# A change to a kernel

A Trainium2 kernel in raw Bass. Each change is traced through the code before it is run; then its result is given, and at the end why.

## The inputs

From the reference program:

~~~python
D_MODEL = 1024
BATCH = 1
SEQ = 1024
DEPTH = 1
DEC_BATCH = 1
DEC_SEQ = 32
PAST_LEN = 2048
CHUNK = 64
D_MIX = D_MODEL
D_MLSTM = D_MIX // 2
N_MLSTM_HEADS = 4
DH = D_MLSTM // N_MLSTM_HEADS
D_POOL = D_MIX - D_MLSTM
POOL_WINDOWS = (2, 4, 8, 16)
N_POOL_GROUPS = len(POOL_WINDOWS)
D_POOL_GROUP = D_POOL // N_POOL_GROUPS
POOL_STATE = max(POOL_WINDOWS) - 1
D_IN = 4 * D_MLSTM + 2 * N_MLSTM_HEADS + D_POOL
N_EXPERT_GROUPS = 4
EXPERTS_PER_GROUP = 4
N_EXPERTS = N_EXPERT_GROUPS * EXPERTS_PER_GROUP
TOP_K_INNER = 2
D_EXPERT = 512
EPS = 1e-6
M_INIT = -1e30
kernel_name = "hymba_mlstm_multipool_hiermoe_stream_step"
_drawn_inputs = setup_inputs
def setup_inputs(seed: int = 0) -> dict:
    key = jax.random.key(seed)
    ks = jax.random.split(key, 24)
    f32 = jnp.float32
    H = N_MLSTM_HEADS
    def nrm(k, shape, scale):
        return jax.random.normal(k, shape, f32) * scale
    b_gates = jnp.concatenate([nrm(ks[8], (DEPTH, H), 0.1),
                               jnp.linspace(3.0, 6.0, H, dtype=f32)[None, :] + nrm(ks[9], (DEPTH, H), 0.1)], axis=-1)
    return {
        'x_prompt': nrm(ks[0], (BATCH, SEQ, D_MODEL), 1.0),
        'x_sample': nrm(ks[1], (DEC_BATCH, DEC_SEQ, D_MODEL), 1.0),
        'state_mlstm_C': nrm(ks[2], (DEPTH, DEC_BATCH, H, DH, DH), 0.05),
        'state_mlstm_n': nrm(ks[3], (DEPTH, DEC_BATCH, H, DH), 0.05),
        'state_mlstm_m': nrm(ks[4], (DEPTH, DEC_BATCH, H), 1.0),
        'cache_pool': nrm(ks[5], (DEPTH, DEC_BATCH, POOL_STATE, D_POOL), 1.0),
        'norm1_g': 1.0 + nrm(ks[6], (DEPTH, D_MODEL), 0.02),
        'w_in': nrm(ks[7], (DEPTH, D_MODEL, D_IN), D_MODEL ** -0.5),
        'b_gates': b_gates,
        'mh_norm_g': 1.0 + nrm(ks[10], (DEPTH, D_MLSTM), 0.02),
        'pool_w': nrm(ks[11], (DEPTH, N_POOL_GROUPS, D_POOL_GROUP, D_POOL_GROUP), D_POOL_GROUP ** -0.5),
        'pool_scale': 1.0 + nrm(ks[12], (DEPTH, D_POOL), 0.1),
        'w_out': nrm(ks[13], (DEPTH, D_MIX, D_MODEL), D_MIX ** -0.5),
        'norm2_g': 1.0 + nrm(ks[14], (DEPTH, D_MODEL), 0.02),
        'w_router_group': nrm(ks[15], (DEPTH, D_MODEL, N_EXPERT_GROUPS), D_MODEL ** -0.5),
        'b_router_group': nrm(ks[16], (DEPTH, N_EXPERT_GROUPS), 0.01),
        'w_router_expert': nrm(ks[17], (DEPTH, D_MODEL, N_EXPERTS), D_MODEL ** -0.5),
        'b_router_expert': nrm(ks[18], (DEPTH, N_EXPERTS), 0.01),
        'w_gate': nrm(ks[19], (DEPTH, N_EXPERTS, D_MODEL, D_EXPERT), D_MODEL ** -0.5),
        'w_up': nrm(ks[20], (DEPTH, N_EXPERTS, D_MODEL, D_EXPERT), D_MODEL ** -0.5),
        'w_down': nrm(ks[21], (DEPTH, N_EXPERTS, D_EXPERT, D_MODEL), D_EXPERT ** -0.5),
        'norm_f_g': 1.0 + nrm(ks[22], (D_MODEL,), 0.02),
    }
def setup_inputs(seed=0):
    import zlib
    import numpy as np
    out = dict(_drawn_inputs(seed))
    spreads = {}
    factors = {'mh_norm_g': 3.517,
     'b_router_group': 5.02,
     'b_router_expert': 25.015,
     'norm_f_g': 8.017,
     'norm2_g': 3.296}
    for name, (base, spread) in spreads.items():
        noise = np.random.default_rng([zlib.crc32(name.encode()), seed]).standard_normal(out[name].shape)
        drawn = base * np.exp(spread * noise) if base else spread * noise
        out[name] = jnp.asarray(drawn.astype(out[name].dtype))
    for name, factor in factors.items():
        out[name] = (out[name] * factor).astype(out[name].dtype)
    return out
~~~

## The kernel

This version passes the check below. Parts that the changes do not touch are left out, as marked.

~~~python
import concourse.bass as bass
from concourse import mybir
from contextlib import ExitStack
def hymba_step(nc, x_prompt, x_sample, state_C, state_n, state_m, cache_pool, norm1_g, w_in, b_gates,
               mh_norm_g, pool_w, pool_scale, w_out, norm2_g, w_rg, b_rg, w_re, b_re,
               w_gate, w_up, w_down, norm_f_g,
               y_prompt, y_sample, C_prompt, n_prompt, m_prompt, pool_prompt,
               C_sample, n_sample, m_sample, pool_sample):
    F32, I32, U32 = mybir.dt.float32, mybir.dt.int32, mybir.dt.uint32
    ALU, ACT, AX = mybir.AluOpType, mybir.ActivationFunctionType, mybir.AxisListType
    P = 128
    D = x_prompt.shape[2]
# ... lines 13 to 17 left out
    DIN = w_in.shape[2]
    NE, FE = w_gate.shape[1], w_gate.shape[3]
    EG = w_rg.shape[2]
    EPG = NE // EG
    EPS = 1e-6
    M_INIT = -1e30
    KD = D // P
    KF = FE // P
    NT = SEQ // P + 1
    LAST = NT - 1
    ROWS = [P] * (NT - 1) + [DEC]
# ... lines 29 to 44 stand in the diff
    YROWS = -(-NB * BLOCK // P) * P
    ye_d = nc.dram_tensor("ye_d", [YROWS, D], F32).ap()
    ctx = ExitStack()
    with ctx:
        def sb(name, shape, dt=F32):
            return ctx.enter_context(nc.sbuf_tensor(name, shape, dt))
        def sem(name):
            return ctx.enter_context(nc.semaphore(name))
        win = sb("win", [P, KD * DIN])
        win_v = win[:, :].rearrange("p (k n) -> p k n", k=KD)
        wg = win[:, 0:KD * FE].rearrange("p (k f) -> p k f", k=KD)
        wu = win[:, KD * FE:2 * KD * FE].rearrange("p (k f) -> p k f", k=KD)
        wd = win[:, 2 * KD * FE:2 * KD * FE + KF * D].rearrange("p (k d) -> p k d", k=KF)
        wout = sb("wout", [P, KD, D])
        xbuf = sb("xbuf", [P, 4, D])
        xn = sb("xn", [P, D])
        hT = sb("hT", [P, KD, P])
        xn2 = sb("xn2", [P, D])
        h2T = sb("h2T", [P, KD, P])
# ... lines 64 to 75 left out
        mixT = sb("mixT", [P, KD, P])
        Cp = sb("Cp", [P, H, V1])
        Cs = sb("Cs", [P, H, V1])
        wr = sb("wr", [P, KD, NR])
        poolw = sb("poolw", [P, NG, GW])
        ident = sb("ident", [P, P])
# ... lines 82 to 87 left out
        ioi = sb("ioi", [P, 64], I32)
        tokid = sb("tokid", [P, NT], I32)
        ecap = sb("ecap", [P, NE])
        zeros = sb("zeros", [P, TABLE // P], I32)
        epst = sb("epst", [P, 1])
# ... lines 93 to 98 stand in the diff
        mhg = sb("mhg", [P, DM])
        cach = dlt[0:HIST, :, :].rearrange("p n w -> p (n w)")
        hist_s = sb("hist_s", [P, NG, HIST])
        ulast = sb("ulast", [P, 2, NG, HIST])
        uout = xn[0:HIST, :].rearrange("p (a n) -> p a n", a=2)
# ... lines 104 to 118 left out
        oh = sb("oh", [P, NT, 3, NE])
        cnt = sb("cnt", [P, NE])
        slotf = sb("slotf", [P, 2, NT])
        yslot = sb("yslot", [P, 2, NT], I32)
        rowof = sb("rowof", [P, NE])
        slots = sb("slots", [P, 2, NT], I32)
        gates = sb("gates", [P, 2, NT])
        tab = dexp[0:1, :, :].rearrange("p h t -> p (h t)")[:, 0:(NB + 1) * NE].rearrange("p (j e) -> p j e", e=NE)
        tabs = kw[:, :, :].rearrange("p h d -> p (h d)")[:, 0:3 * NE + NE * MAXB]
        tabf = kw[0:1, :, :].rearrange("p h d -> p (h d)")[:, 256:256 + 3 * (NB + 1)]
# ... lines 129 to 145 stand in the diff
        nfg = win[:, 14 * D:15 * D]
        yo = [win[:, (15 + i) * D:(16 + i) * D] for i in range(2)]
        scrap = win[:, 17 * D:18 * D]
        xa = [xn[:, :], xn2[:, :]] + [m[:, :, :].rearrange("p k t -> p (k t)") for m in (hT, h2T, mixT)]
        xa += [xbuf[:, t % 4, :] for t in range(NT - 4, NT)]
        B = [ctx.enter_context(nc.psum_tensor(f"bank{i}", [P, 512], F32)) for i in range(8)]
        def bank(i, rows, a, b):
            return B[i][0:rows, 0:a * b].rearrange("p (a b) -> p a b", a=a)
        x_in = [sem(f"x_in{i}") for i in range(4)]
        names = ["win_v", "win_o", "win_q", "win_k", "win_gu", "wout_in", "g1_in", "ident_ready", "yslot_ready", "small_in", "ids_zeroed", "ye_zeroed",
                 "consts", "pool_step", "act_step", "dve_step",
# ... lines 157 to 160 left out
                 "p_ready", "pt_ready", "kt_done", "kw_ready", "num_done", "upd_done", "nsb_ready",
                 "state_ready", "hv_ready", "hs0", "hm_ready", "hmt2_done", "mixa_ready", "u_done",
                 "u_ready", "dlt_ready", "pm_done", "mixb_ready", "out0_done", "out_done", "x1_ready", "rs20",
                 "xn2_ready", "x1_stored", "h2_stored", "h2T_done", "h2T_ready", "lo_done",
                 "lo_read", "rexp_in", "rexp", "route_ready", "rank_done", "rank_read", "slot_ready",
# ... lines 166 to 181 stand in the diff
        def turn_b(t):
            return 3 - t % 2
# ... lines 184 to 190 stand in the diff
                src = x_prompt[0, t * P:(t + 1) * P, :] if t < LAST else x_sample[0, :, :]
                sp.dma_start(xbuf[0:ROWS[t], t % 4, :], src).then_inc(x_in[t % 4], 16)
            load_x(0)
            w_src = w_in[0, :, :].rearrange("(k p) n -> p k n", p=P)
            for c, name in ((V0, "win_v"), (O0, "win_o"), (Q0, "win_q"), (K0, "win_k")):
# ... lines 196 to 199 left out
            after(sp, "small_in", 16 * SMALL)
            sp.dma_start(wout[:, :, :], w_out[0].rearrange("(k p) n -> p k n", p=P)).then_inc(S["wout_in"], 16)
            after(sp, "consts", 1)
            sp.dma_start(ids_d.rearrange("(p n) a -> p (n a)", p=P), zeros[:, :]).then_inc(S["ids_zeroed"], 16)
            load_x(2)
            load_x(3)
            FH, DHALF = FE // 2, D // 2
            def load_gate_up(e, half):
# ... lines 208 to 214 stand in the diff
                                 "a (k p) d -> p (a k) d", p=P)).then_inc(w_loaded[4 + half], 16)
            FILL = 4
            for t in range(NT):
                R = ROWS[t]
                if t < FILL:
                    yz = ye_d[t * YROWS // FILL:(t + 1) * YROWS // FILL, :].rearrange("r (a b) -> (r a) b", b=P)
                    n = YROWS // FILL * (D // P) // P
                    sp.dma_start(yz.rearrange("(p n) b -> p n b", p=P),
                                 zeros[:, 0:P].bitcast(F32).unsqueeze(1).broadcast_to([P, n, P])).then_inc(S["ye_zeroed"], 16)
                if t == LAST:
                    after(sp, "u_done", NT)
                    for half in range(2):
                        load_gate_up(0, half)
                    for half in range(2):
                        load_down(0, half)
# ... lines 230 to 232 left out
                sp.dma_start(h2_d[t * P:t * P + R, :], xn2[0:R, :]).then_inc(S["h2_stored"], 16)
# ... lines 234 to 246 left out
            sp.dma_start(nfg, norm_f_g.rearrange("(a d) -> a d", a=1).broadcast_to([P, D])).then_inc(back, 16)
# ... lines 248 to 252 left out
            for t in range(NT - 4):
                sp.dma_start(xa[t], x1_d[t * P:(t + 1) * P, :]).then_inc(back, 16)
            after(sp, "table_ready", 1)
            nblocks = sp.value_load(tabi[0:1, 2 * (NB + 1):2 * (NB + 1) + 1], min_val=1, max_val=NB)
            with sp.Fori(2, nblocks + 1) as j:
                e = sp.value_load(tabi[0:1, bass.ds(j - 1, 1)], min_val=0, max_val=NE - 1)
                for half in range(2):
                    sp.wait_ge(gu_done[half], 2 * j)
                    load_gate_up(e, half)
                for half in range(2):
                    sp.wait_ge(*((d0_used, j) if half == 0 else (dn_done, 3 * j)))
                    load_down(e, half)
# ... lines 265 to 275 left out
        def _(pool):
            step = [0]
            def link(ins):
                step[0] += 1
                ins.then_inc(S["pool_step"], 1)
                pool.wait_ge(S["pool_step"], step[0])
            g = nc.gpsimd
            link(g.memset(ident[:, :], 0.0))
            g.affine_select(out=ident[:, :], in_=ident[:, :], compare_op=ALU.not_equal, fill=1.0,
                                 base=0, pattern=[[-1, P]], channel_multiplier=1).then_inc(S["ident_ready"], 1)
# ... lines 286 to 288 left out
            link(g.affine_select(out=ustrict[:, :], in_=ones[:, :], compare_op=ALU.is_gt, fill=0.0,
                                 base=0, pattern=[[1, P]], channel_multiplier=-1))
            link(g.memset(sel[:, :, :], 0.0))
            link(g.affine_select(out=sel[:, :, :], in_=sel[:, :, :], compare_op=ALU.not_equal, fill=1.0,
                                 base=0, pattern=[[1, H], [0, P]], channel_multiplier=-1))
            link(g.memset(HM[:, :], 0.0))
            link(g.memset(Cp[:, :, :], 0.0))
            link(g.memset(m0p[:, :], M_INIT))
            link(g.memset(pad[:, :], 0.0))
            link(g.memset(vaug[:, :, :, DH:V1], 1.0))
# ... lines 299 to 304 stand in the diff
                g.tensor_tensor(pad[:, 1:2], pad[:, 0:1], pad[:, 0:1], ALU.mult).then_inc(carried, 1)
            def pool_mean(t):
                R = ROWS[t]
                cur = ubuf[:, t % 2]
                if t == LAST:
                    after(pool, "hist_ready", 1)
# ... lines 311 to 316 left out
                link(g.tensor_tensor(sA[:, :, 0:R + 14], cur[:, :, 0:R + 14], cur[:, :, 1:R + 15], ALU.add))
                link(g.tensor_tensor(sB[:, 1:, 0:R + 12], sA[:, 1:, 0:R + 12], sA[:, 1:, 2:R + 14], ALU.add))
                link(g.tensor_tensor(sA[:, 2:, 0:R + 8], sB[:, 2:, 0:R + 8], sB[:, 2:, 4:R + 12], ALU.add))
                link(g.tensor_tensor(sB[:, 3:, 0:R], sA[:, 3:, 0:R], sA[:, 3:, 8:R + 8], ALU.add))
                if t > 0:
                    after(pool, "pm_done", t)
                for n, (s, o) in enumerate(((sA, 14), (sB, 12), (sA, 8), (sB, 0))):
                    link(g.tensor_tensor(dlt[:, n, 0:R], s[:, n, o:o + R], inv[:, n, 0:R], ALU.mult))
                if t == 0:
                    for n, (s, o) in enumerate(((sA, 14), (sB, 12), (sA, 8), (sB, 0))):
# ... lines 327 to 330 left out
            def causal(t):
                R = ROWS[t]
                after(pool, "p_ready", t + 1)
                g.affine_select(out=dexp[0:R, :, 0:R], in_=dexp[0:R, :, 0:R], compare_op=ALU.is_ge, fill=0.0,
                                base=0, pattern=[[0, H], [1, R]], channel_multiplier=-1).then_inc(S["pt_ready"], 1)
            def scatter(t):
                R = ROWS[t]
                after(pool, "slot_ready", t + 1)
                for n, name in enumerate(("scat0", "scat1")):
                    g.indirect_dma_start(out=ids_d, out_offset=bass.IndirectOffsetOnAxis(
                        ap=slots[0:R, n, t:t + 1].bitcast(U32), axis=0),
                        in_=tokid[0:R, t:t + 1], in_offset=None).then_inc(S[name], 16)
# ... lines 343 to 345 left out
            for i in range(NT + 2):
                if 1 <= i <= NT:
                    causal(i - 1)
                if i < NT:
# ... lines 350 to 384 stand in the diff
                R = ROWS[t]
                if t >= RING:
                    pool.wait_ge(mixed, 2 * (t - RING + 1))
                for n, dst in enumerate((ya, yb)):
                    g.indirect_dma_start(out=dst[t % RING][0:R, :], out_offset=None, in_=ye_d,
                                         in_offset=bass.IndirectOffsetOnAxis(
                                             ap=yslot[0:R, n, t:t + 1].bitcast(U32), axis=0)
                                         ).then_inc(yrows[n][t % RING], 16)
        @block.scalar
        def _(act):
            step = [0]
            def link(ins):
                step[0] += 1
                ins.then_inc(S["act_step"], 1)
                act.wait_ge(S["act_step"], step[0])
            a = nc.scalar
            def rsqrt_start(src, rows, c, n, scale, done):
                link(a.activation(sm[0:rows, c:c + n], src, ACT.Ln, bias=epst[0:rows, :], scale=scale))
                a.activation(sm[0:rows, c + n:c + 2 * n], sm[0:rows, c:c + n], ACT.Exp, scale=-0.5).then_inc(S[done], 1)
            def norm_in(t):
# ... lines 405 to 409 left out
                rsqrt_start(sm[0:R, 0:1], R, 1, 1, 1.0 / D, "rs0")
            def v_o(t):
                R, b = ROWS[t], t % 2
                after(act, "v_done", t + 1)
                a.activation(vaug[0:R, b, :, 0:DH], bank(turn_a(t), R, H, DH), ACT.Copy).then_inc(S["v_ready"], 1)
# ... lines 415 to 417 left out
                a.activation(sig[0:R, b, :], B[turn_b(t)][0:R, :], ACT.Exp, scale=-1.0).then_inc(S["eo_ready"], 1)
            def decay_matrix(t):
# ... lines 420 to 423 left out
                for h in range(H):
                    last = a.activation(dexp[0:R, h, 0:R], bank(4, R, H, R)[:, h], ACT.Exp, bias=hmt[0:R, h:h + 1])
# ... lines 426 to 431 left out
            def q_k(t):
                R, b = ROWS[t], t % 2
                after(act, "q_done", t + 1)
                a.activation(qT[:, b, :, 0:R], bank(turn_a(t), P, H, R), ACT.Copy).then_inc(S["q_ready"], 1)
                after(act, "k_done", t + 1)
                a.activation(kT[:, b, :, 0:R], bank(turn_b(t), P, H, R), ACT.Copy, scale=DH ** -0.5).then_inc(S["k_ready"], 1)
            def gates_u(t):
# ... lines 439 to 445 left out
                a.activation(ubuf[:, b, :, HIST:HIST + R], bank(turn_a(t), P, NG, R), ACT.Copy).then_inc(S["u_ready"], 1)
# ... lines 447 to 460 left out
            def mix_a(t):
                R = ROWS[t]
                after(act, "hmt2_done", t + 1)
                a.activation(mixT[:, 0:H, 0:R], bank(4, P, H, R), ACT.Copy).then_inc(S["mixa_ready"], 1)
            def norm_2(t):
# ... lines 466 to 471 left out
                rsqrt_start(sm[0:R, 8:9], R, 9, 1, 1.0 / D, "rs20")
            def small(dst, src):
                act.dma_start(dst, src, allow_slow_non_contiguous=True).then_inc(S["small_in"], 16)
            act.dma_start(g1[:, :], norm1_g[0, :].rearrange("(k p) -> p k", p=P), allow_slow_non_contiguous=True).then_inc(S["g1_in"], 16)
            act.preload_act_table_set("natural_log_exp_and_others")
            after(act, "dve_step", 1)
            norm_in(0)
            small(bgt[:, :], b_gates[0:1, :].broadcast_to([P, 2 * H]))
# ... lines 480 to 485 stand in the diff
            small(Cs[:, :, 0:DH], state_C[0, 0].rearrange("h d v -> d h v"))
            small(Cs[:, :, DH:V1], state_n[0, 0:1].rearrange("a h d -> d h a"))
            small(wr[:, :, 0:EG], w_rg[0].rearrange("(k p) n -> p k n", p=P))
            small(wr[:, :, EG:NR], w_re[0].rearrange("(k p) n -> p k n", p=P))
            small(brt[:, 0:EG], b_rg[0:1, :].broadcast_to([P, EG]))
            small(brt[:, EG:NR], b_re[0:1, :].broadcast_to([P, NE]))
            after(act, "consts", 1)
# ... lines 493 to 507 left out
                if i < NT:
                    head_exps(i)
                if 1 <= i <= NT:
                    norm_2(i - 1)
# ... lines 512 to 537 stand in the diff
                c = 8 * (t % 2)
                if t >= 2:
                    act.wait_ge(yo_ready, t - 1)
                link(a.activation(scrap[0:R, :], xa[t][0:R, :], ACT.Square, accum_out=sm[0:R, c:c + 1]))
                link(a.activation(sm[0:R, c + 1:c + 2], sm[0:R, c:c + 1], ACT.Ln, bias=epst[0:R, :], scale=1.0 / D))
                a.activation(sm[0:R, c + 2:c + 3], sm[0:R, c + 1:c + 2], ACT.Exp, scale=-0.5).then_inc(fs0, 1)
        @block.vector
        def _(dve):
            step = [0]
            def link(ins):
                step[0] += 1
                ins.then_inc(S["dve_step"], 1)
                dve.wait_ge(S["dve_step"], step[0])
            v = nc.vector
            def wide(x, shape):
                return x.unsqueeze(2).broadcast_to(shape)
            def newton(rows, ss, y0, c, n, scale):
                t1, t2 = sm[0:rows, c:c + n], sm[0:rows, c + n:c + 2 * n]
                link(v.tensor_scalar(t1, ss, scale, EPS, ALU.mult, ALU.add))
                link(v.tensor_tensor(t2, y0, y0, ALU.mult))
                link(v.tensor_tensor(t2, t2, t1, ALU.mult))
                link(v.tensor_scalar(t2, t2, -0.5, 1.5, ALU.mult, ALU.add))
                link(v.tensor_tensor(t1, t2, y0, ALU.mult))
                return t1
            def norm_x(t):
                R = ROWS[t]
                after(dve, "rs0", t + 1)
                r = newton(R, sm[0:R, 0:1], sm[0:R, 2:3], 3, 1, 1.0 / D)
                after(dve, "xT_done", t)
                v.tensor_scalar(xn[0:R, :], xbuf[0:R, t % 4, :], r, None, ALU.mult).then_inc(S["xn_ready"], 1)
            def h_evac(t):
# ... lines 569 to 571 left out
                for n in range(2):
                    last = v.tensor_tensor(hT[:, 4 * n:4 * n + 4, 0:R], bank(n, P, 4, R),
                                           wide(g1[:, 4 * n:4 * n + 4], [P, 4, R]), ALU.mult)
                last.then_inc(S["hT_ready"], 1)
            def h2_evac(t):
# ... lines 577 to 579 left out
                for n in range(2):
                    last = v.tensor_tensor(h2T[:, 4 * n:4 * n + 4, 0:R], bank(n, P, 4, R),
                                           wide(g2[:, 4 * n:4 * n + 4], [P, 4, R]), ALU.mult)
                last.then_inc(S["h2T_ready"], 1)
            def sigmoid_o(t):
                R, b = ROWS[t], t % 2
                after(dve, "eo_ready", t + 1)
                link(v.tensor_scalar(sig[0:R, b, :], sig[0:R, b, :], 1.0, None, ALU.add))
                link(v.reciprocal(sig[0:R, b, :], sig[0:R, b, :]))
                link(v.tensor_tensor(sig[0:R, b, :], sig[0:R, b, :], mhg[0:R, :], ALU.mult))
            def mix_start(t):
# ... lines 591 to 593 left out
                v.tensor_copy(hmt[0:R, :], B[7][0:R, 0:P]).then_inc(S["hmt_ready"], 1)
                after(dve, "dec_done", t + 1)
                v.tensor_copy(dcy[:, :], B[0][:, 0:H]).then_inc(S["dcy_ready"], 1)
                after(dve, "kt_done", t + 1)
                dve.wait_ge(S["hmt_ready"], t + 1)
                v.tensor_tensor(kw[0:R, :, :], bank(6, R, H, DH), wide(hmt[0:R, 96:96 + H], [R, H, DH]),
# ... lines 600 to 602 left out
                v.tensor_tensor(dexp[0:R, :, 0:R], bank(5, R, H, R), dexp[0:R, :, 0:R], ALU.mult).then_inc(S["p_ready"], 1)
            def logits(t):
                R = ROWS[t]
                after(dve, "lo_done", t + 1)
                v.tensor_tensor(rt[0:R, 0:NR], B[7][0:R, 0:NR], brt[0:R, :], ALU.add).then_inc(S["lo_read"], 1)
                dve.wait_ge(S["lo_read"], t + 1)
            def first_max(R, src, mx, onehot, tmp):
                link(v.tensor_reduce(out=mx, in_=src, axis=AX.X, op=ALU.max))
                link(v.tensor_tensor(tmp, src, mx.broadcast_to([R, 4]), ALU.is_equal))
# ... lines 612 to 614 left out
            def routing(t):
# ... lines 616 to 620 left out
                mg, m1, m2 = rt[0:R, 56:57], rt[0:R, 57:58], rt[0:R, 58:59]
# ... lines 622 to 631 left out
                v.tensor_tensor(rt[0:R, 29:30], m2, m1, ALU.subtract).then_inc(S["rexp_in"], 1)
# ... lines 633 to 635 left out
                v.tensor_tensor(oh[0:R, t, 2, :], oh[0:R, t, 0, :], oh[0:R, t, 1, :], ALU.add).then_inc(S["route_ready"], 1)
# ... lines 637 to 641 left out
            def places(t):
# ... lines 643 to 647 left out
                v.tensor_tensor(cnt[:, :], B[7][:, NE:2 * NE], cnt[:, :], ALU.add).then_inc(S["rank_read"], 1)
# ... lines 649 to 652 left out
            def numerators(t):
# ... lines 654 to 661 left out
                v.tensor_tensor(nsb[0:R, 3:4, :], h3[:, 1:2], isb[0:R, 3:4, :], ALU.add).then_inc(S["nsb_ready"], 1)
                st = Cs if t == LAST else Cp
                for h in range(H):
                    src = B[6][:, 2 * V1:3 * V1] if h == 3 else bank(1, P, 3, V1)[:, h]
                    last = v.scalar_tensor_tensor(out=st[:, h, :], in0=st[:, h, :], scalar=dcy[:, h:h + 1], in1=src,
                                                  op0=ALU.mult, op1=ALU.add)
                last.then_inc(S["state_ready"], 1)
            def gate_logs(t):
# ... lines 670 to 679 left out
                v.tensor_scalar(u, e, 1.0, None, ALU.add).then_inc(S["gu1"], 1)
# ... lines 681 to 688 left out
            def head_out(t):
# ... lines 690 to 696 left out
                v.tensor_tensor(isb[0:R, :, 0:DH], nsb[0:R, :, 0:DH], wide(den, [R, H, DH]), ALU.mult).then_inc(S["hv_ready"], 1)
# ... lines 698 to 702 left out
            def scans(t):
# ... lines 704 to 720 left out
                v.tensor_scalar(dec4[:, :], ident[0:H, 0:H], dec1[:, :], None, ALU.mult).then_inc(S["dec4_ready"], 1)
# ... lines 722 to 727 left out
            def residual(t):
                R = ROWS[t]
                for n, (name, b) in enumerate((("out0_done", turn_a(t)), ("out_done", turn_b(t)))):
                    after(dve, name, t + 1)
                    v.tensor_tensor(xbuf[0:R, t % 4, 512 * n:512 * n + 512], B[b][0:R, :],
                                    xbuf[0:R, t % 4, 512 * n:512 * n + 512], ALU.add).then_inc(S["x1_ready"], 1)
# ... lines 734 to 745 left out
            after(dve, "consts", 1)
            link(v.tensor_copy(iof[:, :], ioi[:, :]))
            link(v.tensor_scalar(ecap[:, :], iof[:, 0:NE], float(CAP), None, ALU.mult))
# ... lines 749 to 751 left out
            after(dve, "small_in", 16 * SMALL)
            for i in range(NT + 2):
# ... lines 754 to 769 left out
                if i == 0:
                    after(dve, "hist_done", 1)
                    v.tensor_copy(hist_s[:, :, :], bank(5, P, NG, HIST)).then_inc(S["hist_ready"], 1)
# ... lines 773 to 783 left out
            for n in range(2):
                last = v.tensor_copy(uout[:, n, :], B[4 + n][0:HIST, :])
            last.then_inc(S["ul_out"], 1)
            NJ = NB + 1
            dve.wait_ge(S["rank_read"], NT)
            nb, ci, bs = (tabs[:, c * NE:(c + 1) * NE] for c in range(3))
            big = tabs[:, 3 * NE:3 * NE + NE * MAXB].rearrange("p (e k) -> p e k", e=NE)
            link(v.tensor_scalar(rt[:, 0:MAXB], iof[:, 0:MAXB], float(BLOCK), None, ALU.mult))
            link(v.tensor_tensor(big, wide(cnt[:, :], [P, NE, MAXB]), rt[:, 0:MAXB].unsqueeze(1).broadcast_to([P, NE, MAXB]), ALU.is_gt))
            link(v.tensor_reduce(out=nb, in_=big, axis=AX.X, op=ALU.add))
            link(v.tensor_scalar(nb[:, 0:1], nb[:, 0:1], 1.0, None, ALU.max))
            link(v.tensor_tensor_scan(ci, ones[:, 0:NE], nb, 0.0, ALU.mult, ALU.add))
            link(v.tensor_tensor(bs, ci, nb, ALU.subtract))
            link(v.scalar_tensor_tensor(out=rowof[:, :], in0=bs, scalar=float(BLOCK), in1=ecap[:, :], op0=ALU.mult, op1=ALU.subtract))
# ... lines 798 to 800 left out
            link(v.tensor_tensor(tab[:, :, :], ci.unsqueeze(1).broadcast_to([1, NJ, NE]), wide(jj, [1, NJ, NE]), ALU.is_le))
            link(v.tensor_reduce(out=ej, in_=tab[:, :, :], axis=AX.X, op=ALU.add))
            link(v.tensor_scalar(ej, ej, float(NE - 1), None, ALU.min))
            link(v.tensor_tensor(tab[:, :, :], iof[0:1, 0:NE].unsqueeze(1).broadcast_to([1, NJ, NE]), wide(ej, [1, NJ, NE]), ALU.is_equal))
            link(v.tensor_tensor(tab[:, :, :], tab[:, :, :], bs.unsqueeze(1).broadcast_to([1, NJ, NE]), ALU.mult))
            link(v.tensor_reduce(out=bj, in_=tab[:, :, :], axis=AX.X, op=ALU.add))
            link(v.tensor_tensor(rj, jj, bj, ALU.subtract))
            link(v.tensor_scalar(rj, rj, float(BLOCK), None, ALU.mult))
            link(v.scalar_tensor_tensor(out=rj, in0=ej, scalar=float(CAP), in1=rj, op0=ALU.mult, op1=ALU.add))
            link(v.tensor_scalar(rj, rj, float(NE * CAP), None, ALU.min))
            link(v.tensor_copy(tabi[:, 0:NJ], ej))
# ... lines 812 to 826 stand in the diff
            link(v.tensor_tensor(slotf[:, :, :], slotf[:, :, :], rt[:, 0:2 * NT].rearrange("p (a t) -> p a t", a=2), ALU.add))
            v.tensor_copy(yslot[:, :, :], slotf[:, :, :]).then_inc(S["yslot_ready"], 1)
            with dve.Fori(1, nblocks + 1) as j:
                for f in range(KF):
# ... lines 831 to 847 stand in the diff
                dve.wait_ge(fs0, t + 1)
                r = newton(R, sm[0:R, c:c + 1], sm[0:R, c + 2:c + 3], c + 3, 1, 1.0 / D)
                if t >= 2:
                    dve.wait_ge(y_out[b], 16 * (t // 2))
                v.scalar_tensor_tensor(out=yo[b][0:R, :], in0=xa[t][0:R, :], scalar=r, in1=nfg[0:R, :],
# ... lines 853 to 860 left out
        def _(pe):
            def mm(out, lhsT, rhs, first=True, last=True):
                return nc.tensor.matmul(out, lhsT, rhs, start=first, stop=last)
            def transposed(b, src, rows, name, n=4, sems=S):
                for k in range(n):
                    ins = nc.tensor.transpose(bank(b, P, n, rows)[:, k], src[:, k * P:(k + 1) * P], ident[0:rows, 0:rows])
# ... lines 867 to 885 left out
            def rows_by(b, t, c, w, name):
                R = ROWS[t]
                for k in range(KD):
                    last = mm(B[b][0:R, 0:w], hT[:, k, 0:R], win_v[:, k, c:c + w], k == 0, k == KD - 1)
                last.then_inc(S[name], 1)
            def cols_by(b, t, c, name):
                R = ROWS[t]
                for n in range(4):
                    for k in range(KD):
                        last = mm(bank(b, P, 4, R)[:, n], win_v[:, k, c + n * P:c + (n + 1) * P], hT[:, k, 0:R],
                                  k == 0, k == KD - 1)
                last.then_inc(S[name], 1)
            def mix_start(t):
# ... lines 899 to 901 left out
                nc.tensor.transpose(B[7][0:R, 0:P], HM[:, 0:R], ident[:, :]).then_inc(S["hmT_done"], 1)
                after(pe, "mixa_ready", t)
                for h in range(H):
                    last = mm(bank(4, R, H, R)[:, h], sel[:, h, 0:R], A4[:, 0:R])
# ... lines 906 to 910 left out
                mm(B[0][:, 0:H], ones[0:H, :], dec4[:, :]).then_inc(S["dec_done"], 1)
# ... lines 912 to 914 left out
                for h in range(H):
                    last = mm(bank(5, R, H, R)[:, h], kT[:, b, h, 0:R], qT[:, b, h, 0:R])
                last.then_inc(S["st_done"], 1)
                after(pe, "state_ready", t)
                for h in range(H):
                    last = nc.tensor.transpose(bank(6, R, H, DH)[:, h], kT[:, b, h, 0:R], ident[:, :])
# ... lines 921 to 974 left out
            def out_of_heads(t):
                R = ROWS[t]
                after(pe, "mixa_ready", t + 1)
                for n, (b, name) in enumerate(((turn_a(t), "out0_done"), (turn_b(t), "out_done"))):
                    for k in range(H):
                        last = mm(B[b][0:R, :], mixT[:, k, 0:R], wout[:, k, 512 * n:512 * n + 512], False, k == H - 1)
                    last.then_inc(S[name], 1)
            def router(t):
# ... lines 983 to 985 left out
                after(pe, "rank_read", t)
                after(pe, "hmt_ready", min(t + 1, NT))
                for k in range(KD):
                    last = mm(B[7][0:R, 0:NR], h2T[:, k, 0:R], wr[:, k, :], k == 0, k == KD - 1)
                last.then_inc(S["lo_done"], 1)
            def ranks(t):
# ... lines 992 to 994 left out
                mm(B[7][0:R, 0:NE], ustrict[0:R, 0:R], oh[0:R, t, 2, :])
                mm(B[7][:, NE:2 * NE], ones[0:R, :], oh[0:R, t, 2, :]).then_inc(S["rank_done"], 1)
            after(pe, "ident_ready", 1)
            x_transposes(0)
            for i in range(NT + 2):
# ... lines 1000 to 1023 left out
                if i == 0:
                    after(pe, "consts", 1)
                    after(pe, "small_in", 16 * SMALL)
                    for n in range(NG):
                        last = nc.tensor.transpose(bank(5, P, NG, HIST)[:, n], cach[:, n * GW:(n + 1) * GW],
                                                   ident[0:HIST, 0:HIST])
# ... lines 1030 to 1046 left out
                    out_of_heads(i - 1)
            after(pe, "ul_ready", 2)
            after(pe, "mixa_ready", NT)
            after(pe, "nsb_ready", NT)
            for n in range(2):
# ... lines 1052 to 1074 stand in the diff
                            pe.wait_ge(w_loaded[f + n], 16 * j)
# ... lines 1076 to 1108 stand in the diff
def kernel(**inputs):
    import numpy as _np
    import concourse.bacc as _bacc
    from concourse import mybir as _mybir
# ... lines 1113 to 1125 left out
    for i, shape in enumerate(shapes):
# ... lines 1127 to 1130 left out
~~~

## The check

Each version is built for the chip and then run in the instruction-level simulator with its race detector on. The run must end, and the outputs must be finite and agree with the reference within bounds. A version can fail by a data race, a semaphore race, a deadlock, NaN or inf, wrong values, a read of memory that it has not written, or a refusal by the build. The simulator fills memory that was never written with NaN and refuses most reads of bytes that still belong to an earlier tile. The race detector takes semaphore waits and drains, with what follows from them, as order. Queue order serves between TensorE's matmuls and transposes, except in the row-tile case below; on another engine it does not order a compute instruction's write after an earlier compute instruction's read, whatever the distance. It also counts as data races, when nothing orders them, two engines on one PSUM bank and 32-partition quadrant, reads included; two matmuls from different row tiles of one tiling mode into one bank and quadrant; and two Pool instructions in which different Q7 cores both read or both write the same 16 partitions, the cores being counted from each operand's start partition. A wait on an engine's compute instruction covers its earlier compute instructions. Most reads of SBUF or PSUM bytes last written under another tensor's name are refused, padding included.

## Change 1, to the kernel above

~~~diff
--- before.py
+++ after.py
@@ -29,16 +29,15 @@
     TOK = SEQ + DEC
     V1 = DH + 1
     Q0, K0, V0, O0, G0, U0 = 0, DM, 2 * DM, 3 * DM, 4 * DM, 4 * DM + 2 * H
-    HALF = 75
-    BLOCK = 2 * HALF
+    NP, RP, NQ = 5, 30, 4
+    BLOCK = NP * RP
+    PIECE = D // NQ
     MAXB = -(-TOK // BLOCK)
     CAP = MAXB * BLOCK
     NB = NE + (2 * TOK - NE) // BLOCK
-    TABLE = -(-(NE * CAP + BLOCK) // P) * P
+    TABLE = -(-(NE * CAP + 32 * NP) // P) * P
     NR = EG + NE
-    XB = ((0, 0, 3), (1, 3, 6), (4, 6, 8))
-    YB = (0, 5, 1, 6)
-    YQ = (0, 2, 1, 3)
+    YB = ((5, 0, 3), (6, 3, 6), (7, 6, 8))
     ids_d = nc.dram_tensor("ids_d", [TABLE, 1], I32).ap()
     h2_d = nc.dram_tensor("h2_d", [TOK, D], F32).ap()
     x1_d = nc.dram_tensor("x1_d", [TOK, D], F32).ap()
@@ -93,6 +92,8 @@
         pad = sb("pad", [1, 2])
         g1 = sb("g1", [P, KD])
         g2 = sb("g2", [P, KD])
+        g2m = sb("g2m", [P, KD])
+        qcol = sb("qcol", [P, 1], I32)
         psc = sb("psc", [P, NG])
         bgt = sb("bgt", [P, 2 * H])
         brt = sb("brt", [P, NR])
@@ -129,17 +130,17 @@
         picks = sig[:, 0, 0:NT * NE].rearrange("p (t e) -> p t e", t=NT)
         tabi = sb("tabi", [1, 2 * (NB + 1) + 1], I32)
         off = 2 * KD * FE + KF * D
-        xg = wout[0:HALF, 0:2, :]
-        xgT = wout[:, 2:4, :].rearrange("p a b -> p (a b)")[:, 0:KD * BLOCK].rearrange(
-            "p (k n) -> p k n", k=KD)
-        yT = wout[:, 4:6, :].rearrange("p a b -> p (a b)")[:, 0:KD * BLOCK].rearrange(
-            "p (k n) -> p k n", k=KD)
-        yrow = wout[0:HALF, 6:8, :]
+        xg = wout[:, 0:2, :].rearrange("p a b -> p (a b)")[:, 0:NP * PIECE].rearrange("p (a d) -> p a d", a=NP)
+        xgT = wout[:, 2:4, :].rearrange("p a b -> p (a b)")[:, 0:KD * NP * 32].rearrange(
+            "p (k a i) -> p k a i", k=KD, a=NP)
+        yrow = wout[:, 4:6, :].rearrange("p a b -> p (a b)")[:, 0:NP * PIECE].rearrange("p (a d) -> p a d", a=NP)
         hid = win[:, off:off + KF * BLOCK].rearrange("p (k n) -> p k n", k=KF)
         off += KF * BLOCK
         sgl = win[:, off:off + 2 * BLOCK].rearrange("p (k n) -> p k n", k=2)
         off += 2 * BLOCK
-        idt = win[0:HALF, off:off + 2].bitcast(I32)
+        idraw = win[:, off:off + NP].bitcast(I32)
+        off += NP
+        idt = win[:, off:off + NP].bitcast(I32)
         RING = 4
         ya = [win[:, (2 * i) * D:(2 * i + 1) * D] for i in range(RING)]
         yb = [win[:, (2 * i + 1) * D:(2 * i + 2) * D] for i in range(RING)]
@@ -166,16 +167,15 @@
                  "scat0", "scat1", "hist_done", "hist_ready", "ul_ready", "ulT_done", "ul_out",
                  "stores", "table_ready"]
         S = {n: sem(n) for n in names}
-        gathered = [sem(f"gathered{n}") for n in range(2)]
+        gathered = sem("gathered")
         yrows = [[sem(f"yrows{n}{b}") for b in range(RING)] for n in range(2)]
         y_out = [sem(f"y_out{b}") for b in range(2)]
         w_loaded = [sem(f"w_loaded{c}") for c in range(6)]
-        ids_in, y_stored, carried = sem("ids_in"), sem("y_stored"), sem("carried")
-        gx_done, gx_ready = sem("gx_done"), sem("gx_ready")
+        ids_in, y_stored, carried, idx_step = sem("ids_in"), sem("y_stored"), sem("carried"), sem("idx_step")
+        xt_raw, gx_ready = sem("xt_raw"), sem("gx_ready")
         gu_done = [sem("gu0_done"), sem("gu1_done")]
         silu_ready, hid_ready, d0_used = sem("silu_ready"), sem("hid_ready"), sem("d0_used")
-        dn_done, yT_ready, yb_done = sem("dn_done"), sem("yT_ready"), sem("yb_done")
-        y_act, y_dve = sem("y_act"), sem("y_dve")
+        dn_done, y_ready = sem("dn_done"), sem("y_ready")
         mixed, fs0, yo_ready, back = sem("mixed"), sem("fs0"), sem("yo_ready"), sem("back")
         def turn_a(t):
             return 2 + t % 2
@@ -184,7 +184,7 @@
         def after(eng, name, count):
             eng.wait_ge(S[name], count)
         block = ctx.enter_context(nc.Block())
-        SMALL = 13
+        SMALL = 14
         @block.sync
         def _(sp):
             def load_x(t):
@@ -208,7 +208,7 @@
                 for n, (dst, src) in enumerate(((wg, w_gate), (wu, w_up))):
                     sp.dma_start(dst[:, :, half * FH:(half + 1) * FH],
                                  src[0, bass.ds(e, 1), :, half * FH:(half + 1) * FH].rearrange(
-                                     "a (k p) f -> p (a k) f", p=P)).then_inc(w_loaded[2 * half + n], 16)
+                                     "a (p k) f -> p (a k) f", p=P)).then_inc(w_loaded[2 * half + n], 16)
             def load_down(e, half):
                 sp.dma_start(wd[:, :, half * DHALF:(half + 1) * DHALF],
                              w_down[0, bass.ds(e, 1), :, half * DHALF:(half + 1) * DHALF].rearrange(
@@ -299,6 +299,8 @@
             link(g.memset(ubuf[:, :, :, 0:HIST], 0.0))
             for n in range(NG):
                 link(g.memset(inv[:, n, :], 1.0 / (2 << n)))
+            for q in range(NQ):
+                link(g.memset(qcol[32 * q:32 * q + 32, :], q))
             link(g.iota(ioi[:, :], pattern=[[1, 64]], base=0, channel_multiplier=0))
             g.iota(tokid[:, :], pattern=[[P, NT]], base=0, channel_multiplier=1).then_inc(S["consts"], 1)
             def carry_wait():
@@ -350,35 +352,42 @@
                     pool_mean(i)
                 if 2 <= i:
                     scatter(i - 2)
+            h2_q = h2_d.rearrange("t (q d) -> (t q) d", q=NQ)
             def gather_tokens():
-                for n in range(2):
-                    g.indirect_dma_start(out=xg[:, n, :], out_offset=None, in_=h2_d,
-                                         in_offset=bass.IndirectOffsetOnAxis(ap=idt[:, n:n + 1].bitcast(U32), axis=0)
-                                         ).then_inc(gathered[n], 16)
+                for c in range(NP):
+                    g.indirect_dma_start(out=xg[:, c, :], out_offset=None, in_=h2_q,
+                                         in_offset=bass.IndirectOffsetOnAxis(ap=idt[:, c:c + 1].bitcast(U32), axis=0)
+                                         ).then_inc(gathered, 16)
             def load_ids(row):
-                pool.dma_start(idt, ids_d[bass.ds(row, BLOCK), :].rearrange("(p c) a -> p (c a)", p=HALF)
-                               ).then_inc(ids_in, 16)
+                src = ids_d[bass.ds(row, 32 * NP), :].rearrange("(i a) o -> i (a o)", a=NP)
+                pool.dma_start(idraw, src.unsqueeze(0).broadcast_to([NQ, 32, NP])).then_inc(ids_in, 16)
+            def rows_of_ids():
+                g.tensor_scalar(idraw, idraw, NQ, None, ALU.mult).then_inc(idx_step, 1)
+            def add_quarter():
+                g.tensor_tensor(idt, idraw, qcol[:, :].broadcast_to([P, NP]), ALU.add).then_inc(carried, 1)
             after(pool, "h2_stored", 16 * NT)
             after(pool, "out_done", NT)
             load_ids(0)
             pool.wait_ge(ids_in, 16)
+            rows_of_ids()
+            pool.wait_ge(idx_step, 1)
+            add_quarter()
+            pool.wait_ge(carried, 1)
             gather_tokens()
             after(pool, "table_ready", 1)
             nblocks = pool.value_load(tabi[0:1, 2 * (NB + 1):2 * (NB + 1) + 1], min_val=1, max_val=NB)
-            pool.sem_inc(carried, 2)
             with pool.Fori(2, nblocks + 2) as j:
                 row = pool.value_load(tabi[0:1, bass.ds(j + NB, 1)], min_val=0, max_val=NE * CAP)
-                pool.wait_ge(carried, j)
-                pool.wait_ge(gx_done, 3 * j)
                 load_ids(row)
                 pool.wait_ge(ids_in, 16 * j)
-                carry_wait()
+                rows_of_ids()
+                pool.wait_ge(idx_step, j)
+                pool.wait_ge(gx_ready, j - 1)
+                add_quarter()
+                pool.wait_ge(carried, j)
                 gather_tokens()
-            pool.wait_ge(y_stored, 16 * nblocks + 16)
-            pool.wait_ge(yb_done, 4 * nblocks + 4)
-            pool.wait_ge(carried, nblocks + 2)
-            for n in range(2):
-                pool.wait_ge(gathered[n], 16 * nblocks + 16)
+            pool.wait_ge(y_stored, 16 * NQ * nblocks + 16 * NQ)
+            pool.wait_ge(gathered, 16 * NP * nblocks + 16 * NP)
             carry_wait()
             after(pool, "yslot_ready", 1)
             for t in range(NT):
@@ -480,6 +489,7 @@
             small(mhg[:, :], mh_norm_g[0:1, :].broadcast_to([P, DM]))
             small(psc[:, :], pool_scale[0, :].rearrange("(k p) -> p k", p=P))
             small(g2[:, :], norm2_g[0, :].rearrange("(k p) -> p k", p=P))
+            small(g2m[:, :], norm2_g[0, :].rearrange("(p k) -> p k", p=P))
             small(poolw[:, :, :], pool_w[0].rearrange("g d e -> d g e"))
             small(cach, cache_pool[0, 0])
             small(m0s[:, :], state_m[0, 0:1, :].rearrange("a h -> h a"))
@@ -512,26 +522,18 @@
             after(act, "table_ready", 1)
             after(act, "ye_zeroed", 16 * 4)
             nblocks = act.value_load(tabi[0:1, 2 * (NB + 1):2 * (NB + 1) + 1], min_val=0, max_val=NB)
-            for signal, credit in ((silu_ready, 4), (yT_ready, 3), (y_act, 2), (y_stored, 16)):
+            for signal, credit in ((silu_ready, 4), (y_stored, 16 * NQ)):
                 act.sem_inc(signal, credit)
             with act.Fori(1, nblocks + 1) as j:
                 for f in range(KF):
                     act.wait_ge(gu_done[f // 2], 2 * j + (f % 2 + 1))
                     act.wait_ge(hid_ready, 4 * j + max(f - 1, 0))
                     a.activation(sgl[:, f % 2, :], B[2 + f % 2][:, 0:BLOCK], ACT.Silu).then_inc(silu_ready, 1)
-                for n, (m0, m1) in enumerate(((0, 3), (3, 6), (6, 8))):
-                    act.wait_ge(dn_done, 3 * j + (n + 1))
-                    a.activation(yT[:, m0:m1, :], bank(5 + n, P, m1 - m0, BLOCK), ACT.Copy).then_inc(yT_ready, 1)
-                act.wait_ge(y_stored, 16 * j)
-                for q in (1, 3):
-                    act.wait_ge(yb_done, 4 * j + (YQ.index(q) + 1))
-                    a.activation(yrow[:, q // 2, 512:1024], B[YB[q]][0:HALF, :], ACT.Copy).then_inc(y_act, 1)
-                act.wait_ge(y_act, 2 * j + 2)
-                act.wait_ge(y_dve, 2 * j + 2)
-                act.dma_start(ye_d[bass.ds(j * BLOCK - BLOCK, BLOCK), :].rearrange("(p c) d -> p c d", p=HALF), yrow
-                              ).then_inc(y_stored, 16)
-            act.wait_ge(y_stored, 16 * nblocks + 16)
-            act.wait_ge(yb_done, 4 * nblocks + 4)
+                act.wait_ge(y_ready, 3 * j + 3)
+                rows = ye_d[bass.ds(j * BLOCK - BLOCK, BLOCK), :].rearrange("(i a) d -> i a d", a=NP)
+                for q in range(NQ):
+                    act.dma_start(rows[:, :, q * PIECE:(q + 1) * PIECE], yrow[32 * q:32 * q + RP, :, :]).then_inc(y_stored, 16)
+            act.wait_ge(y_stored, 16 * NQ * nblocks + 16 * NQ)
             for t in range(NT):
                 R = ROWS[t]
                 act.wait_ge(mixed, 2 * (t + 1))
@@ -812,15 +814,19 @@
             link(v.tensor_copy(tabi[:, NJ:2 * NJ], rj))
             v.tensor_copy(tabi[:, 2 * NJ:2 * NJ + 1], ci[:, NE - 1:NE]).then_inc(S["table_ready"], 1)
             dve.wait_ge(S["table_ready"], 1)
-            def gather_evac(j):
-                for n, (b, k0, k1) in enumerate(XB):
-                    dve.wait_ge(gx_done, 3 * j + (n + 1))
-                    v.tensor_tensor(xgT[:, k0:k1, :], bank(b, P, k1 - k0, BLOCK), wide(g2[:, k0:k1], [P, k1 - k0, BLOCK]),
-                                    ALU.mult).then_inc(gx_ready, 1)
+            def gather_turn(j):
+                dve.wait_ge(gathered, 16 * NP * j)
+                v.transpose(xgT.rearrange("p k a i -> p a k i"), xg.rearrange("p a (i k) -> p a k i", k=KD)).then_inc(xt_raw, 1)
+                dve.wait_ge(xt_raw, j)
+                flat = xgT.rearrange("p k a i -> p k (a i)")
+                v.tensor_tensor(flat, flat, wide(g2m[:, :], [P, KD, NP * 32]), ALU.mult).then_inc(gx_ready, 1)
+            def y_window(b, n):
+                at = B[b][:, 0:n * BLOCK]
+                return bass.AP(at.tensor, at.offset, [list(at.ap[0]), [BLOCK, n], [RP, NP], [1, 32]])
             nblocks = dve.value_load(tabi[0:1, 2 * NJ:2 * NJ + 1], min_val=0, max_val=NB)
-            for signal, credit in ((gx_ready, 3), (hid_ready, 4), (y_dve, 2)):
+            for signal, credit in ((hid_ready, 4), (y_ready, 3)):
                 dve.sem_inc(signal, credit)
-            gather_evac(1)
+            gather_turn(1)
             for n in range(2):
                 link(v.tensor_tensor(picks, oh[:, :, n, :], rowof[:, :].unsqueeze(1).broadcast_to([P, NT, NE]), ALU.mult))
                 link(v.tensor_reduce(out=rt[:, NT * n:NT * n + NT], in_=picks, axis=AX.X, op=ALU.add))
@@ -831,17 +837,23 @@
                     dve.wait_ge(silu_ready, 4 * j + (f + 1))
                     v.tensor_tensor(hid[:, f, :], B[2 + f % 2][:, BLOCK:2 * BLOCK], sgl[:, f % 2, :],
                                     ALU.mult).then_inc(hid_ready, 1)
-                gather_evac(j + 1)
-                dve.wait_ge(y_stored, 16 * j)
-                for q in (0, 2):
-                    dve.wait_ge(yb_done, 4 * j + (YQ.index(q) + 1))
-                    v.tensor_copy(yrow[:, q // 2, 0:512], B[YB[q]][0:HALF, :]).then_inc(y_dve, 1)
+                dve.wait_ge(gu_done[1], 2 * j + 2)
+                gather_turn(j + 1)
+                dve.wait_ge(y_stored, 16 * NQ * j)
+                for n, (b, m0, m1) in enumerate(YB):
+                    dve.wait_ge(dn_done, 3 * j + (n + 1))
+                    v.transpose(yrow[:, :, 32 * m0:32 * m1].rearrange("p a (m i) -> p m a i", i=32),
+                                y_window(b, m1 - m0)).then_inc(y_ready, 1)
             def combine(t):
                 R = ROWS[t]
                 for n, src in enumerate((ya, yb)):
                     dve.wait_ge(yrows[n][t % RING], 16 * (t // RING + 1))
-                    v.scalar_tensor_tensor(out=xa[t][0:R, :], in0=src[t % RING][0:R, :], scalar=gates[0:R, n, t:t + 1],
-                                           in1=xa[t][0:R, :], op0=ALU.mult, op1=ALU.add).then_inc(mixed, 1)
+                    for q in range(NQ):
+                        xq = xa[t][0:R, :].rearrange("p (m q i) -> p m q i", m=KD, q=NQ)[:, :, q, :]
+                        yq = src[t % RING][0:R, q * PIECE:(q + 1) * PIECE].rearrange("p (m i) -> p m i", m=KD)
+                        last = v.scalar_tensor_tensor(out=xq, in0=yq, scalar=gates[0:R, n, t:t + 1], in1=xq,
+                                                      op0=ALU.mult, op1=ALU.add)
+                    last.then_inc(mixed, 1)
                     dve.wait_ge(mixed, 2 * t + n + 1)
             def norm_out(t):
                 R, b, c = ROWS[t], t % 2, 8 * (t % 2)
@@ -1052,23 +1064,13 @@
                 for c in range(NG):
                     last = nc.tensor.transpose(B[4 + n][0:HIST, c * GW:(c + 1) * GW], ulast[:, n, c, :], ident[:, :])
             last.then_inc(S["ulT_done"], 1)
-            def gather_transposes(j):
-                for n in range(2):
-                    pe.wait_ge(gathered[n], 16 * j)
-                for (b, k0, k1) in XB:
-                    for k in range(k0, k1):
-                        for n in range(2):
-                            last = nc.tensor.transpose(bank(b, P, k1 - k0, BLOCK)[:, k - k0, n * HALF:(n + 1) * HALF],
-                                                       xg[:, n, k * P:(k + 1) * P], ident[0:HALF, 0:HALF])
-                    last.then_inc(gx_done, 1)
             after(pe, "ul_out", 1)
-            for signal, credit in ((gx_done, 3), (gu_done[0], 2), (gu_done[1], 2), (dn_done, 3), (d0_used, 1), (yb_done, 4)):
+            for signal, credit in ((gu_done[0], 2), (gu_done[1], 2), (dn_done, 3), (d0_used, 1)):
                 pe.sem_inc(signal, credit)
-            gather_transposes(1)
             after(pe, "table_ready", 1)
             nblocks = pe.value_load(tabi[0:1, 2 * (NB + 1):2 * (NB + 1) + 1], min_val=0, max_val=NB)
             with pe.Fori(1, nblocks + 1) as j:
-                pe.wait_ge(gx_ready, 3 * j + 3)
+                pe.wait_ge(gx_ready, j)
                 for f in range(KF):
                     if f % 2 == 0:
                         for n in range(2):
@@ -1076,33 +1078,21 @@
                     pe.wait_ge(hid_ready, 4 * j + max(f - 1, 0))
                     for n, w in enumerate((wg, wu)):
                         for k in range(KD):
-                            last = mm(B[2 + f % 2][:, n * BLOCK:(n + 1) * BLOCK], w[:, k, f * P:(f + 1) * P], xgT[:, k, :],
-                                      k == 0, k == KD - 1)
+                            last = mm(B[2 + f % 2][:, n * BLOCK:(n + 1) * BLOCK].rearrange("p (a i) -> p a i", a=NP),
+                                      w[:, k, f * P:(f + 1) * P], xgT[:, k, :, 0:RP], k == 0, k == KD - 1)
                     last.then_inc(gu_done[f // 2], 1)
-                pe.wait_ge(y_dve, 2 * j)
-                gather_transposes(j + 1)
                 pe.wait_ge(hid_ready, 4 * j + 4)
-                pe.wait_ge(yT_ready, 3 * j)
-                pe.wait_ge(y_act, 2 * j)
-                for m in range(KD):
-                    if m % 4 == 0:
-                        pe.wait_ge(w_loaded[4 + m // 4], 16 * j)
-                    n = m // 3
-                    for k in range(KF):
-                        last = mm(bank(5 + n, P, 3, BLOCK)[:, m % 3], wd[:, k, m * P:(m + 1) * P], hid[:, k, :],
-                                  k == 0, k == KF - 1)
-                    if m in (2, 5, 7):
-                        last.then_inc(dn_done, 1)
-                    if m == 3:
-                        last.then_inc(d0_used, 1)
-                pe.wait_ge(gx_ready, 3 * j + 6)
-                for q in YQ:
-                    pe.wait_ge(yT_ready, 3 * j + (2 if q % 2 == 0 else 3))
-                    for m in range(4):
-                        k = 4 * (q % 2) + m
-                        last = nc.tensor.transpose(B[YB[q]][0:HALF, m * P:(m + 1) * P],
-                                                   yT[:, k, (q // 2) * HALF:(q // 2 + 1) * HALF], ident[:, :])
-                    last.then_inc(yb_done, 1)
+                pe.wait_ge(y_ready, 3 * j)
+                for n, (b, m0, m1) in enumerate(YB):
+                    for m in range(m0, m1):
+                        if m % 4 == 0:
+                            pe.wait_ge(w_loaded[4 + m // 4], 16 * j)
+                        for k in range(KF):
+                            last = mm(B[b][:, (m - m0) * BLOCK:(m - m0 + 1) * BLOCK], wd[:, k, m * P:(m + 1) * P], hid[:, k, :],
+                                      k == 0, k == KF - 1)
+                        if m == 3:
+                            last.then_inc(d0_used, 1)
+                    last.then_inc(dn_done, 1)
 _INS = ['x_prompt', 'x_sample', 'state_mlstm_C', 'state_mlstm_n', 'state_mlstm_m', 'cache_pool', 'norm1_g', 'w_in',
         'b_gates', 'mh_norm_g', 'pool_w', 'pool_scale', 'w_out', 'norm2_g', 'w_router_group', 'b_router_group',
         'w_router_expert', 'b_router_expert', 'w_gate', 'w_up', 'w_down', 'norm_f_g']
~~~

### Trace

1. Hunks in order.
- Constants: NP=5, RP=30, NQ=4, BLOCK=150 as before, PIECE=256. TABLE formula and YB change.
- New `g2m`, `qcol`.
- Views of `wout`: xg, xgT, yrow, now 128 partitions. `idraw` and `idt` in `win`.
- Semaphores: one `gathered`, plus `idx_step`, `xt_raw`, `y_ready`. `gx_done`, `yT_ready`, `yb_done`, `y_act`, `y_dve` go.
- SMALL becomes 14. Gate and up weights load as `(p k)`.
- Pool: qcol memsets, `h2_q`, id arithmetic, five gathers.
- ACT: loses the yT and yrow copies and issues four stores.
- DVE: `gather_turn`, `y_window`, two kinds of transpose, combine in quarters.
- PE: loses both transpose groups. Down goes to banks 5, 6, 7.

2. Space. TABLE: 19200+160=19360, rounded to 19456; 19200+150 also rounds to 19456. The last row is at most 19200, and 19200+160 fits. In `win`, off=12288, hid ends at 12888, sgl at 13188, idraw at 13193, idt at 13198. `nfg` starts at 14336. Each `wout` pair holds 2048 and 1280 are used. New tensors add 36 bytes.

3. Does `load_ids` deliver the right ids? Source is `"(i a) o -> i (a o)"` with a=5, repeated four times. Partition 32q+i, column a gets ids[row+5i+a]. i=30,31 read ten ids past the block, which are zeros or real token ids, so they are in range. The destination is [128,5] and the source [4,32,5]; both have 640 elements in the same order. The destination steps partitions in dim 0 only. No printed DMA pairs unequal shapes, so builder acceptance remains a small open risk. The Trainium skill does not say.

4. Index arithmetic: `rows_of_ids` gives at most 4·1055=4220, exact in fp32. `add_quarter` adds q from qcol, written in four linked memsets at 0/32/64/96. Row 4·token+q of `h2_q` is feature 256q onward. All five gathers fill 128 partitions of xg, so no hole remains.

5. Pool semaphores. First pass: ids_in 16, idx_step 1, carried 1. j=2: 32, 2, 2, with gx_ready≥1. Last, j=nblocks+1, is the same form. Can the id load overwrite idraw while it is read? `pool.wait_ge(carried, j)` of the previous pass completes the reader. Can idt be changed under the gather? gx_ready≥j-1 comes after DVE's `gathered` ≥80(j-1), all five DMAs at full count. The sharing problem the DMA page warns of needs a later DMA in flight, and the next five are issued only after that wait.

6. Is xg free at first use? `after(pool, "out_done", NT)` covers PE's last read of wout and win_v. DVE reaches xgT through `gathered`, hence after it.

7. The input transpose. Source shape is [p, a, k, i'] with feature 8i'+k, destination [p, a, k, i]. In 32x32 blocks xgT[32q+i', k, a, i] = h2[tok(i,a)][256q+8i'+k], and 256q+8i'=8p. The weights `"a (p k) f -> p (a k) f"` hold row 8p+k at [p,k], and g2m `"(p k) -> p k"` the same. The contraction matches. Both operands have three free dims, fp32, in SBUF. h2_d holds xn2 without g2, so one multiplication is right.

8. `xt_raw`≥j separates transpose and in-place multiply. gx_ready has no credit and PE waits for j. Does turn j+1 overwrite xgT under PE? `dve.wait_ge(gu_done[1], 2 * j + 2)`: credit 2, f=2 gives 2j+1, f=3 gives 2j+2. All reads are over.

9. Gate/up: output [128,5,30], moving xgT[:,k,:,0:30], column 30a+i. Bank 2+f%2 holds two finished groups in sequence, 300 columns. hid_ready waits are unchanged, so ACT and DVE never meet PE there.

10. Down: bank 5 takes m 0-2, bank 6 m 3-5, bank 7 m 6-7. Guard `y_ready`≥3j: credit 3 at j=1, 6 at j=2, so every earlier window has been read. Does ACT still hold a bank from the first phase, now that its credits are gone? `hid_ready` 4j+4 needs silu_ready, which follows ACT's arrival there; closed through DVE. d0_used is raised at m=3 (1+(j-1)=j for SP), dn_done at m=2,5,7 (3j for SP). w_loaded[5] is awaited at m=4.

11. hid at j+1 against down j: DVE needs silu, silu needs gu_done of a later matmul, and matmuls complete in order.

12. `y_window` is [150,n],[30,5],[1,32]. Cell a=4 of the last m runs to 150n+1: columns 450-451 in banks 5 and 6, 300-301 in bank 7. Inside 512. Are they written? Banks 5 and 6 were filled across 512 columns by `bank(5, R, H, R)` and `bank(6, R, H, DH)`. For bank 7 the printed writes reach columns 0:128, 0:32, 0:20 and now 0:300. Whether hidden PE lines 921 to 974 write wider is not shown. A never-written pair would be NaN read by DVE. It would enter only stream positions 30 and 31, i.e. yrow partitions 32q+30 and 32q+31, and `yrow[32 * q:32 * q + RP]` leaves those out. Output values are safe; only a reader check could object.

13. Output transpose: yrow[32g+i, a, 32m+c] = y[tok(i,a)][128m+32g+c]. Store row 5i+a, columns 256g+32m+c: matches the id order. `combine` reads (m i) in quarter q and adds to `(m q i)`: feature 128m+32q+i. Agreed. The VectorE read of PSUM is one fp32 input, its output SBUF.

14. y_stored: credit 64, four stores of 16 per block. DVE at j waits 64j, so earlier blocks are out. ACT waits y_ready 3j+3, which needs that. End: 64·nblocks+64. Only one set is in flight per wait, so the sum is unambiguous.

15. Tail. Pool writes ya and yb over wg and wu after y_stored's full count, which follows all matmuls. gathered ≥80·nblocks+80 matches nblocks+1 rounds. combine increments mixed on the fourth instruction only; a wait on it covers the other three, and the quarters are disjoint.

16. SMALL: g2m adds a fourteenth small DMA, and the three waits printed use 16·SMALL. Removed names have no printed remaining use.

17. Weighing: layout, counts and WAR guards agree throughout. The riskiest new access is bank 7 columns 300-301 in `y_window`; the stored slice of 30 partitions keeps it from outputs, though its first writer is not printed. Second is the unequal-shape id DMA. The forecast is a pass, with those two as residual doubt.

Verdict before the run: it passes the check (chance of passing: 69 in 100).

### Result

The version read memory that it had not written, or went out of bounds.

~~~text
RuntimeError: Attempt to read data for psum tensor bank7 (id: 8) accessed memory that's partially uninitialized
~~~

## Trying a fix

Step 12 found this read. `y_window(7, 2)` ends at column 150+120+31=301, while the printed bank 7 writes stop at column 299, so `bank7` is partially uninitialized at 300-301. Excluding stream positions 30 and 31 from the store does not excuse the read; both columns need one ordered write.

~~~diff
--- before.py
+++ after.py
@@ -789,4 +789,5 @@
             NJ = NB + 1
             dve.wait_ge(S["rank_read"], NT)
+            link(v.memset(B[7][:, 2 * BLOCK:2 * BLOCK + 32 - RP], 0.0))
             nb, ci, bs = (tabs[:, c * NE:(c + 1) * NE] for c in range(3))
             big = tabs[:, 3 * NE:3 * NE + NE * MAXB].rearrange("p (e k) -> p e k", e=NE)
~~~

The memset writes exactly columns 300-301 on 128 partitions. It follows the last rank read, and its link completes before `table_ready`, which PE awaits before the down matmuls; those never write these columns, and their flags leave the data there. Banks 5 and 6 apparently passed the same kind of read. What remains is a left-out late user of bank 7, or a second fault in the stores, the combine or later blocks. Chance of passing: 79 in 100.

The patched version passed the check.

The pass confirms that columns 300-301 of bank 7 lacked a writer, and the check found no second fault behind them; it says nothing of a chip, on which the patched version was not run. The memset gives the two columns a defined value and gives up no part of the change, at the price of one linked Vector instruction. It only quiets the check: the values read there reach only partitions that are never stored, so the outputs are the same with or without it. Columns 450-451 of banks 5 and 6 still rest on first-phase writes; a memset there would remove that reliance.

## Why change 1 failed

For most reads, those of this VectorE transpose included, the check judges every byte that the instruction reads, whether or not its value is used later. Before the change, ACT copied `bank(5 + n, P, m1 - m0, BLOCK)`, exactly the columns that the down matmuls had written.

On a chip the overrun would hold old PSUM data (the Trainium skill's PSUM page: data persists). The transpose moves it to partitions 32q+30 and 32q+31, which are not stored. Only the checker objects.

The trace in hindsight. Step 12 went wrong at its close. It had the right bank and columns, then let "Output values are safe; only a reader check could object" settle it. The check is stated to fail "a read of memory that it has not written", so use of the value does not matter. Step 17 repeated this by naming the stored slice as what keeps the access from the outputs; that slice prevents wrong values, not the read. Step 12 applied the right test to banks 5 and 6, naming a 512-column writer for each. For bank 7 no printed line supplied one, and that should have moved the forecast to a failure by a read of unwritten memory.

The numbers that decide the other risks recount correctly: TABLE 19456, index at most 4223, the y_stored credit of 64, and the DVE guard 2j+2. The unequal-shape DMA doubted in step 3 was accepted by the build, and the patched version passed with it.

To carry over. When a change reads PSUM in 32-wide pieces at a narrower pitch, compute the end column of the last piece in each bank and name the instruction that wrote the overrun; discarding those lanes afterwards does not satisfy a written-memory check.
